# A change to a kernel

A Trainium2 kernel in raw Bass. Each change is traced through the code before it is run; then its result is given, and at the end why.

## The inputs

From the reference program:

~~~python
D_MODEL = 1024
BATCH = 1
SEQ = 512
DEPTH = 2
CHUNK = 64
MEM_LEN = 256
Q_BLOCK = 128
RMS_EPS = 1e-6
NEG_INF = -1e30
FOX_HEAD_DIM = 64
FOX_HEADS = (D_MODEL // 2) // FOX_HEAD_DIM
DIFF_QK_DIM = 64
DIFF_V_DIM = 2 * DIFF_QK_DIM
DIFF_HEADS = (D_MODEL // 2) // DIFF_V_DIM
ATTN_IN_WIDTH = 3 * FOX_HEADS * FOX_HEAD_DIM + FOX_HEADS + DIFF_HEADS * (4 * DIFF_QK_DIM + DIFF_V_DIM)
MLSTM_HEADS = 4
MLSTM_V_DIM = D_MODEL // MLSTM_HEADS
MLSTM_QK_DIM = MLSTM_V_DIM // 2
MLSTM_CONV = 4
MLSTM_IN_WIDTH = 2 * MLSTM_HEADS * MLSTM_QK_DIM + 2 * MLSTM_HEADS * MLSTM_V_DIM + 2 * MLSTM_HEADS
XATTN_HEADS = 4
XATTN_HEAD_DIM = D_MODEL // XATTN_HEADS
D_FF = 256 * math.ceil(8 * D_MODEL / 3 / 256)
FFN_CONV = 3
N_EVEN = (DEPTH + 1) // 2
N_ODD = DEPTH // 2
DEPTH_2 = 1
A_WIDTH = D_MODEL // 2
A_HEAD = 64
A_HEADS = A_WIDTH // A_HEAD
A_DECAY_RANK = 64
A_ICLR_RANK = 64
A_GATE_RANK = 128
GN_EPS = 64e-5
B_WIDTH = D_MODEL // 2
B_BLOCKS = 8
B_BLOCK = B_WIDTH // B_BLOCKS
def setup_inputs(seed=0):
    out = dict(first_inputs(seed))
    for name, value in second_inputs(seed + 1).items():
        if name != "x":
            out[name + "_2"] = value
    return out
def setup_inputs(seed=0):
    import zlib
    import numpy as np
    out = dict(_drawn_inputs(seed))
    spreads = {}
    factors = {'xattn_norm': 8.0,
     'mem_norm': 3.641,
     'diff_lk1': 4.104,
     'diff_lq2': 4.137,
     'mlstm_b_i': 62.53,
     'mlstm_head_norm': 3.059,
     'w2_2': 2.888,
     'a0_2': 3.747,
     'lnx_g_2': 8.0,
     'lnx_b_2': 18.074,
     'b_rgate_2': 26.23,
     'b_igate_2': 6.768,
     'b_rg_2': 8.49,
     'b_re_2': 10.85,
     'g_final_2': 9.606,
     'conv_b_2': 2.695,
     'g_ffn_2': 2.857,
     'b_ada_f_2': 3.122}
    for name, (base, spread) in spreads.items():
        noise = np.random.default_rng([zlib.crc32(name.encode()), seed]).standard_normal(out[name].shape)
        drawn = base * np.exp(spread * noise) if base else spread * noise
        out[name] = __import__('jax').numpy.asarray(drawn.astype(out[name].dtype))
    for name, factor in factors.items():
        out[name] = (out[name] * factor).astype(out[name].dtype)
    return out
~~~

## The kernel

This version passes the check below. Parts that the changes do not touch are left out, as marked.

~~~python
import math
from contextlib import ExitStack
import concourse.bass as bass
import numpy as np
from concourse import mybir
ACT = mybir.ActivationFunctionType
ALU = mybir.AluOpType
AX = mybir.AxisListType
F32 = mybir.dt.float32
F32R = mybir.dt.float32r
I32 = mybir.dt.int32
P = 128
T = 512
D = 1024
KT = D // P
# ... lines 16 to 47 left out
class WeightRing:
    def __init__(self, slots, slots_r, ready):
        self.slots, self.slots_r, self.ready, self.loads = slots, slots_r, ready, [0] * len(slots)
class Units:
    def __init__(self, ring, ap):
        self.ring, self.ap = ring, ap
        self.n, self.per, _, self.width = ap.shape
# ... lines 55 to 59 left out
    def load(self, sp, i, s):
        sp.dma_start(self.ring.slots[s][:, 0:self.width], self.ap[i, s]).then_inc(self.ring.ready[s], 16)
    def wait(self, pe, i, s):
        pe.wait_ge(self.ring.ready[s], 16 * (self.base[s] + 1) + 16 * i)
    def tile(self, s, k, m, w):
        return self.ring.slots[s][:, k * w + m * P:k * w + (m + 1) * P]
    def rows(self, s, k, w, c0, c1):
        return self.ring.slots[s][:, k * w + c0:k * w + c1]
# ... lines 68 to 73 left out
class Own:
    def __init__(self, eng, sem, i=0, per=0):
        self.eng, self.sem, self.base, self.n = eng, sem, i * per, 0
# ... lines 77 to 79 left out
    def wait(self):
        self.eng.wait_ge(self.sem, self.base + self.n)
class Core:
# ... lines 83 to 118 left out
    def clear(self, numbers):
        numbers = sorted(numbers)
        first = numbers[0]
        for a, b in zip(numbers, numbers[1:] + [None]):
            if b != a + 1:
                self.nc.gpsimd.sem_clear(range(first, a + 1))
                first = b
    def stage(self, ctx, tag):
        nc = self.nc
        sem = lambda name: self.flag(ctx, name)
        sb = lambda name, shape, dt=F32: ctx.enter_context(nc.sbuf_tensor(f"{tag}_{name}", shape, dt))
        return sem, sb
    def col(self, name, j=0, rows=P):
        c = self.where[name] + j
        return self.vecs[0:rows, c:c + 1]
    def cols(self, name, n, rows=P):
        c = self.where[name]
        return self.vecs[0:rows, c:c + n]
    def col_at(self, name, j, rows=P):
        return self.vecs[0:rows, bass.ds(j + self.where[name], 1)]
class Split:
    def __init__(self, hi, lo):
        self.hi, self.lo = hi, lo
    def cut(self, a, b):
        return Split(self.hi[:, a:b], self.lo[:, a:b])
def split_products(nc, out, left, right, first, last):
    nc.tensor.matmul(out, left.hi, right.hi, start=first, stop=False)
    nc.tensor.matmul(out, left.hi, right.lo, start=False, stop=False)
    return nc.tensor.matmul(out, left.lo, right.hi, start=False, stop=last)
def split_xn(g, lo):
    return [Split(g.xn_r[:, k, :], lo[1][:, k, :]) for k in range(KT)]
class Norm:
    def __init__(self, g, ctx, gain, shift=None, out=None, lo=None, early=False):
# ... lines 152 to 163 left out
        self.lo = None if lo is None else lo[0]
        if lo is not None:
            self.rounded, self.split_dve, self.split_pool = (g.flag(ctx, n) for n in ("rounded", "split_dve", "split_pool"))
            self.split = split_xn(g, lo)
# ... lines 168 to 183 left out
    def scalar_rest(self, act):
        g = self.g
        if self.lo is not None:
            for k in range(KT):
                act.wait_ge(self.scaled, k + 1)
                g.nc.scalar.activation(self.split[k].hi, self.lo[:, k, :], ACT.Copy).then_inc(self.rounded, 1)
# ... lines 190 to 212 left out
    def vector(self, dve):
# ... lines 214 to 218 left out
        if self.lo is not None:
            for k in range(KT):
                g.nc.vector.scalar_tensor_tensor(self.lo[:, k, :], g.x[:, k, :], self.gain[:, k:k + 1], self.rstd[:, :],
                                                 ALU.mult, ALU.mult).then_inc(self.scaled, 1)
                if k % 2:
                    dve.wait_ge(self.rounded, k)
                    g.nc.vector.tensor_tensor(self.split[k - 1].lo, self.lo[:, k - 1, :], self.split[k - 1].hi,
                                              ALU.subtract).then_inc(self.split_dve, 1)
# ... lines 227 to 230 left out
    def gpsimd(self, pool):
        for k in range(1, KT, 2):
            pool.wait_ge(self.rounded, k + 1)
            self.g.nc.gpsimd.tensor_tensor(self.split[k].lo, self.lo[:, k, :], self.split[k].hi, ALU.subtract).then_inc(self.split_pool, 1)
    def wait_tile(self, eng, k):
        eng.wait_ge((self.split_dve, self.split_pool)[k % 2], k // 2 + 1)
    def wait(self, eng):
        if self.lo is not None:
            eng.wait_ge(self.split_dve, KT // 2)
            eng.wait_ge(self.split_pool, KT // 2)
        else:
            eng.wait_ge(self.xn_ready, KT)
# ... lines 243 to 258 left out
def stage_setup(g, coming):
    nc = g.nc
    with ExitStack() as ctx:
# ... lines 262 to 266 left out
        step = g.flag(ctx, "step")
# ... lines 268 to 279 left out
        def _(pool):
            for t, value in ((g.ident, 0.0), (g.mean_all, 1.0 / D), (g.mean_256, 1.0 / 256), (g.mean_128, 1.0 / 128),
                             (g.ones, 1.0), (g.head_sum, 0.0), (g.causal, 0.0), (g.causal_T, 0.0), (g.chunked, 0.0)):
                nc.gpsimd.memset(t[:, :], value).then_inc(made, 1)
            for j, value in enumerate((RMS_EPS, 1e-12, 64e-5)):
# ... lines 285 to 311 left out
            nc.scalar.activation(g.std[:, :], g.bank[7][:, :], ACT.Sqrt, bias=g.eps[:, 0:1]).then_inc(std_ready, 1)
            act.wait_ge(dots_summed, 1)
            nc.scalar.activation(lam[:, :], g.bank[1][:, 0:2], ACT.Exp).then_inc(dots_exp, 1)
        @block.tensor
        def _(pe):
            pe.wait_ge(filled, 1)
            for k in range(KT):
                pe.wait_ge(squared, k + 1)
                nc.tensor.matmul(g.bank[7][:, :], g.mean_all[:, :], g.square[:, k % 2, :],
                                 start=(k == 0), stop=(k == KT - 1)).then_inc(summed, 1)
            pe.wait_ge(dots, 2)
            nc.tensor.matmul(g.bank[1][:, 0:2], g.ones[:, :], prod[:, :], start=True, stop=True).then_inc(dots_summed, 1)
        @block.vector
        def _(dve):
            dve.wait_ge(vecs_in, 16)
            for j in range(2):
                nc.vector.tensor_tensor(prod[:, j:j + 1], g.col("diff_l", 2 * j), g.col("diff_l", 2 * j + 1),
                                        ALU.mult).then_inc(dots, 1)
            own = Own(dve, step)
            dve.wait_ge(std_ready, 1)
            own.did(nc.vector.reciprocal(g.rstd[:, :], g.std[:, :]))
            dve.wait_ge(dots_exp, 1)
            own.did(nc.vector.scalar_tensor_tensor(g.neg_lam[:, :], lam[:, 1:2], -LAMBDA_INIT, lam[:, 0:1],
                                                   ALU.add, ALU.subtract))
def stage_dense_residual(g, units, coming, src, gate=None, columns=None):
    nc = g.nc
    units.begin()
    rounds = units.n
    with ExitStack() as ctx:
        sem, sb = g.stage(ctx, f"dense{units.base[0]}")
        w_rounded, s_rounded, w_split, s_split, used, done, read, passed = (
            sem(n) for n in ("w_rounded", "s_rounded", "w_split", "s_split", "used", "product_done", "bank_read", "passed"))
# ... lines 344 to 350 stand in the diff
                    k = 2 * i + b
                    step(i, b, k, slice(k, k + 1) if isinstance(i, int) else bass.ds(k, 1))
            both(0)
            if between:
                between(eng)
# ... lines 356 to 364 stand in the diff
                for b in range(2):
                    sp.wait_ge(w_split, 2 * i + b - 1)
                    units.load(sp, i, b)
                    for s in more[2 * b:2 * b + 2]:
                        beside.load(sp, i, s)
            if beside:
                places = range(beside.PLACES)
                beside.first_loads(sp)
                with sp.Fori(1, beside.rounds) as i:
                    both(i, places)
                for i in range(beside.rounds, rounds):
                    both(i, places[0:beside.n - beside.PLACES * i])
            else:
                with sp.Fori(1, rounds) as i:
                    both(i)
            sp.wait_ge(w_split, 2 * rounds)
# ... lines 381 to 412 stand in the diff
                if not last:
                    mm.then_inc(used, 1)
            steps(pe, step)
        @block.vector
        def _(dve):
# ... lines 418 to 425 stand in the diff
            for m in range(KT):
                dve.wait_ge(done, m + 1)
                here = g.x[:, m, :]
                if gate is None:
                    nc.vector.tensor_tensor(here, g.bank[m][:, :], here, ALU.add).then_inc(read, 1)
                else:
                    nc.vector.scalar_tensor_tensor(here, g.bank[m][:, :], gate[:, m:m + 1], here, ALU.mult, ALU.add).then_inc(read, 1)
            if beside:
                beside.end(dve)
FOX_UNITS = tuple(range(DIFF_HEADS, DIFF_HEADS + FOX_PAIRS))
UNITS = FOX_PAIRS + DIFF_HEADS
LOGITS = ((6, 0, ((3, 0),)), (7, 1, ((3, 0),)), (3, 0, ((2, 0), (0, 384))), (4, 1, ((2, 0), (0, 384))),
          (5, 0, ((1, 0),)), (2, 1, ((1, 0),)))
NLOG = len(LOGITS)
LOGITS_READ = {bank: n + 1 for n, (bank, _, _) in enumerate(LOGITS)}
PROJECTED = (3, 4, 5)
TURN_EVEN, TURN_ODD, VALUES, V_TURNED, HEAD_MEAN = 0, 1, 0, 1, 7
BLOCKS = (3, 2, 1, 0)
def stage_attention(g, units, coming):
    nc = g.nc
    units.begin()
    scale = HALF ** -0.5
    maps = [2 if u in FOX_UNITS else 1 for u in range(UNITS)]
    groups = [4 * sum(maps[:u]) for u in range(UNITS + 1)]
    heads_before = lambda u: min(u, DIFF_HEADS)
    place = lambda u: u - DIFF_HEADS if u in FOX_UNITS else FOX_PAIRS + u
    STARTS = (0, 32, 64, 96)
    K = STARTS[-1] + FOX_HEADS
    ROWS = (slice(0, 32 + FOX_HEADS), slice(HALF, K))
    with ExitStack() as ctx:
        sem, sb = g.stage(ctx, "attention")
# ... lines 457 to 460 left out
        values_done, mixed, step = sem("values_done"), sem("mixed"), sem("step")
# ... lines 462 to 467 left out
        w_rounded, w_split, passed = sem("w_rounded"), sem("w_split"), sem("passed")
        norm = Norm(g, ctx, g.cols("mix_norm0", KT), lo=two_names(nc, ctx, "attention_xn_lo", [P, KT, T]), early=True)
# ... lines 470 to 499 left out
        def _(pe):
            def project(u, j, tiles=range(KT)):
                if u == 0:
                    pe.wait_ge(w_split, j + 1)
                else:
                    if j == 0:
                        pe.wait_ge(w_split, u + 3)
# ... lines 507 to 512 left out
            def logits(u):
# ... lines 514 to 517 left out
                for one, two in zip(LOGITS[0::2], LOGITS[1::2]):
                    if one[0] == PROJECTED[2]:
                        pe.wait_ge(vT_ready, u + 1)
                    for n, (qb, c) in enumerate(one[2]):
                        keys = (qb + 1) * P
                        for bank, m, _ in (one, two):
                            half = slice(m * HALF, (m + 1) * HALF)
# ... lines 525 to 535 left out
            def values(u):
                for turned in (turned_even, turned_odd):
                    pe.wait_ge(turned, groups[u + 1] // 2)
                for kb in range(TT):
                    for m in range(maps[u]):
                        own = slice(m * HALF, (m + 1) * HALF) if u in FOX_UNITS else slice(0, P)
# ... lines 542 to 549 left out
            def turn(u, m):
# ... lines 551 to 553 left out
                for n, qb in enumerate(BLOCKS):
# ... lines 555 to 610 left out
        def _(act):
            def round_weights(u):
                units.wait(act, u // 2, u % 2)
                nc.scalar.activation(w[u % 2].hi, whole[u % 2], ACT.Copy).then_inc(w_rounded, 1)
            def read_queries(u):
                act.wait_ge(proj_done, 3 * u + 1)
                nc.scalar.activation(qT[:, :], g.bank[PROJECTED[0]][:, :], ACT.Copy, scale=scale).then_inc(q_ready, 1)
            def read_values(u):
                act.wait_ge(proj_done, 3 * u + 3)
                nc.scalar.activation(vT[:, :], g.bank[PROJECTED[2]][:, :], ACT.Copy).then_inc(vT_ready, 1)
            def exponentials(u):
                for j, (bank, m, places) in enumerate(LOGITS):
# ... lines 623 to 628 left out
            def turned(u, m):
                for n, qb in ((0, 3), (2, 1)):
                    act.wait_ge(turned_done, groups[u] + 4 * m + n + 1)
                    nc.scalar.activation(probs_T[:, m, 0:qb + 1, qb * P:(qb + 1) * P],
                                         g.bank[TURN_EVEN][:, 0:(qb + 1) * P].rearrange("p (a b) -> p a b", b=P),
                                         ACT.Copy).then_inc(turned_even, 1)
            def read_mixed(u):
                act.wait_ge(values_done, u + 1)
                nc.scalar.activation(g.mix[:, place(u), :], g.bank[VALUES][:, :], ACT.Copy).then_inc(mixed, 1)
# ... lines 638 to 645 left out
            nc.scalar.activation(w_forget.hi, g.cols("w_forget", KT * FOX_HEADS), ACT.Copy).then_inc(forget_rounded, 1)
            units.wait(act, 0, 0)
            nc.scalar.activation(first_part(w[0].hi, 0), first_part(whole[0], 0), ACT.Copy).then_inc(w_rounded, 1)
            norm.scalar_rest(act)
            for j in range(1, 3):
                nc.scalar.activation(first_part(w[0].hi, j), first_part(whole[0], j), ACT.Copy).then_inc(w_rounded, 1)
            act.wait_ge(mem_summed, 1)
            nc.scalar.activation(g.square[:, 1, 0:MEM], g.bank[0][:, 0:MEM], ACT.Sqrt, bias=g.eps[:, 0:1]).then_inc(mem_std, 1)
            for t, t_r in ((g.ident, eye_r), (g.causal, causal_r), (g.chunked, chunked_r)):
                mask = nc.scalar.activation(t_r[:, :], t[:, :], ACT.Copy)
# ... lines 656 to 662 left out
            nc.scalar.activation(F_r[:, :], g.bank[0][0:K, :], ACT.Copy).then_inc(sums_rounded, 1)
# ... lines 664 to 681 left out
        def _(pool):
            def rest(u):
                pool.wait_ge(w_rounded, u + 3)
                pool.sem_inc(passed, 1)
                nc.gpsimd.tensor_tensor(w[u % 2].lo, whole[u % 2], w[u % 2].hi, ALU.subtract).then_inc(w_split, 1)
            def first_rest(j):
                pool.wait_ge(w_rounded, j + 1)
                nc.gpsimd.tensor_tensor(first_part(w[0].lo, j), first_part(whole[0], j), first_part(w[0].hi, j), ALU.subtract)\
                  .then_inc(w_split, 1)
# ... lines 691 to 693 left out
            nc.gpsimd.tensor_tensor(w_forget.lo, g.cols("w_forget", KT * FOX_HEADS), w_forget.hi, ALU.subtract).then_inc(forget_split, 1)
# ... lines 695 to 705 left out
        def _(dve):
# ... lines 707 to 714 left out
            nc.vector.tensor_scalar(z[:, :], g.bank[6][0:FOX_HEADS, :], g.col("fox_bf", rows=FOX_HEADS), None, ALU.add).then_inc(gate_read, 1)
# ... lines 716 to 729 left out
            def split_sums():
                dve.wait_ge(sums_rounded, 1)
                for first in STARTS[1::2]:
                    low = slice(first, first + FOX_HEADS)
                    nc.vector.tensor_tensor(F_r[low, :], g.bank[0][low, :], F_r[low, :], ALU.subtract).then_inc(forget_ready, 1)
# ... lines 735 to 737 left out
            def maxima(u):
                for j, (bank, m, places) in enumerate(LOGITS):
# ... lines 740 to 789 left out
def stage_cross_attention(g, units, coming, layer):
    nc = g.nc
    units.begin()
    HD = D // X_HEADS
    KEY, VALUE, QUERY = range(3)
    scale = HD ** -0.5
    with ExitStack() as ctx:
        sem, sb = g.stage(ctx, f"cross{layer}")
        norm = Norm(g, ctx, g.cols(f"xattn_norm{layer}", KT), lo=two_names(nc, ctx, f"xattn{layer}_xn_lo", [P, KT, T]))
        mem_scaled, mem_rounded, mem_split = (sem(n) for n in ("mem_scaled", "mem_rounded", "mem_split"))
        w_rounded, w_split = [[sem(f"w_{what}{s}") for s in range(3)] for what in ("rounded", "split")]
        proj_done, q_ready, k_ready, v_ready, passed = (sem(n) for n in ("proj_done", "q_ready", "k_ready", "v_ready", "passed"))
# ... lines 802 to 815 left out
        def heads(eng, step):
            with eng.Fori(0, last - 1) as i:
# ... lines 818 to 829 left out
        def _(pe):
            def keys_values(i, first=False):
                keys(i)
                values(i, first)
            def keys(i):
                pe.wait_ge(w_split[KEY], i + 1)
# ... lines 836 to 840 left out
            def values(i, first=False):
                pe.wait_ge(w_split[VALUE], i + 1)
                if not first:
# ... lines 844 to 849 left out
            def queries(i, first=False):
                pe.wait_ge(w_split[QUERY], i + 1)
                for m in range(2):
                    for k in range(KT):
                        c = k * HD + m * P
                        if first and m == 0:
# ... lines 856 to 858 left out
            def step(i, later):
                pe.wait_ge(q_ready, 2 * i + 2)
                pe.wait_ge(k_ready, i + 1)
                pe.wait_ge(mixed, 2 * i + 1)
                for b in range(2):
                    for j in range(2):
                        qb = 2 * b + j
                        for m in range(2):
                            mm = nc.tensor.matmul(g.bank[4 + b][:, j * MEM:(j + 1) * MEM], qT[:, m, qb * P:(qb + 1) * P],
                                                  kT[:, m, :], start=(m == 0), stop=(m == 1))
                    mm.then_inc(logits_done, 1)
                if later:
                    keys_values(i + 1)
                    queries(i + 1)
                pe.wait_ge(p_ready, i + 1)
                for t in range(2):
                    for qb in range(TT):
                        mm = nc.tensor.transpose(g.bank[6 + t][:, qb * P:(qb + 1) * P], probs[:, qb, t * P:(t + 1) * P], g.ident[:, :])
                    mm.then_inc(turned_done, 1)
                pe.wait_ge(pT_ready, 2 * i + 2)
                pe.wait_ge(v_ready, i + 1)
                for m in range(2):
                    for t in range(2):
                        mm = nc.tensor.matmul(g.bank[4 + m][:, :], v[:, t, m * P:(m + 1) * P], probs_T[:, t, :],
                                              start=(t == 0), stop=(t == 1))
                    mm.then_inc(values_done, 1)
            pe.sem_inc(mixed, 1)
# ... lines 886 to 889 left out
            values(0, first=True)
            queries(0, first=True)
            heads(pe, step)
        @block.scalar
        def _(act):
            def round_weights(i, s):
                units.wait(act, i, s)
                nc.scalar.activation(w[s].hi, whole[s], ACT.Copy).then_inc(w_rounded[s], 1)
            def read_queries(i):
                for m in range(2):
                    act.wait_ge(proj_done, 4 * i + m + 3)
                    nc.scalar.activation(qT[:, m, :], g.bank[m][:, :], ACT.Copy, scale=scale).then_inc(q_ready, 1)
            def step(i, later):
                for b in range(2):
                    act.wait_ge(max_done, 2 * i + b + 1)
                    for j in range(2):
                        qb = 2 * b + j
                        e = nc.scalar.activation(probs[:, qb, :], g.bank[4 + b][:, j * MEM:(j + 1) * MEM], ACT.Exp,
                                                 bias=neg_max[:, qb:qb + 1], accum_out=total[:, qb:qb + 1])
                    e.then_inc(exp_done, 1)
                if later:
                    round_weights(i + 1, QUERY)
                    if later == 2:
                        round_weights(i + 2, KEY)
                        round_weights(i + 2, VALUE)
                    read_queries(i + 1)
                for m in range(2):
                    act.wait_ge(values_done, 2 * i + m + 1)
                    nc.scalar.activation(g.mix[:, bass.ds(2 * i + m, 1), :], g.bank[4 + m][:, :], ACT.Copy).then_inc(mixed, 1)
            round_weights(0, KEY)
            for k in range(KT):
                act.wait_ge(mem_scaled, k + 1)
                nc.scalar.activation(mem[k].hi, mem_lo[:, k, :], ACT.Copy).then_inc(mem_rounded, 1)
# ... lines 923 to 932 left out
        def _(pool):
            def rest(i, s):
                pool.wait_ge(w_rounded[s], i + 1)
                pool.sem_inc(passed, 1)
                nc.gpsimd.tensor_tensor(w[s].lo, whole[s], w[s].hi, ALU.subtract).then_inc(w_split[s], 1)
# ... lines 938 to 944 left out
        def _(dve):
            def rest(i):
                dve.wait_ge(w_rounded[QUERY], i + 1)
                nc.vector.tensor_tensor(w[QUERY].lo, whole[QUERY], w[QUERY].hi, ALU.subtract).then_inc(w_split[QUERY], 1)
# ... lines 949 to 954 left out
            def step(i, later):
                for b in range(2):
                    dve.wait_ge(logits_done, 2 * i + b + 1)
                    nc.vector.tensor_reduce(neg_max[:, 2 * b:2 * b + 2], g.bank[4 + b][:, :].rearrange("p (a b) -> p a b", b=MEM),
                                            AX.X, ALU.max, negate=True).then_inc(max_done, 1)
                dve.wait_ge(exp_done, 2 * i + 2)
                nc.vector.reciprocal(inv[:, :], total[:, :]).then_inc(inv_ready, 1)
                dve.wait_ge(inv_ready, i + 1)
                for qb in range(TT):
                    p = nc.vector.tensor_scalar(probs[:, qb, :], probs[:, qb, :], inv[:, qb:qb + 1], None, ALU.mult)
                p.then_inc(p_ready, 1)
                if later:
                    rest(i + 1)
                    read_keys(i + 1)
                for t in range(2):
                    dve.wait_ge(turned_done, 2 * i + t + 1)
                    nc.vector.tensor_copy(probs_T[:, t, :], g.bank[6 + t][:, :]).then_inc(pT_ready, 1)
                if later:
                    dve.wait_ge(values_done, 2 * i + 2)
                    read_values(i + 1)
# ... lines 975 to 977 left out
            for k in range(KT):
                dve.wait_ge(mem_rounded, k + 1)
                nc.vector.tensor_tensor(mem[k].lo, mem_lo[:, k, :], mem[k].hi, ALU.subtract).then_inc(mem_split, 1)
# ... lines 981 to 985 left out
def stage_ffn_up(g, units, coming, layer, h):
# ... lines 987 to 989 left out
    with ExitStack() as ctx:
        sem, sb = g.stage(ctx, f"up{layer}")
        y = sb("y", [P, 4, T])
        norm = Norm(g, ctx, g.cols(f"ffn_norm{layer}", KT), lo=two_names(nc, ctx, f"up{layer}_xn_lo", [P, KT, T]))
        done, now_done, tap1_done, conv_done, gelu_done, h_done = (
            sem(n) for n in ("product_done", "now_done", "tap1_done", "conv_done", "gelu_done", "h_done"))
        w_rounded, w_split, passed = (sem(n) for n in ("w_rounded", "w_split", "passed"))
# ... lines 997 to 1002 left out
        def _(sp):
            with sp.Fori(1, units.n) as i:
                for s in range(2):
                    sp.wait_ge(w_split, 2 * i + s - 1)
                    units.load(sp, i, s)
            sp.wait_ge(w_split, 2 * units.n)
            first_loads(sp, coming)
        @block.tensor
        def _(pe):
            norm.tensor(pe)
            with pe.Fori(0, units.n) as i:
                for b in range(4):
                    if b % 2 == 0:
                        pe.wait_ge(w_split, 2 * i + b // 2 + 1)
# ... lines 1017 to 1024 left out
        def _(act):
            act.sem_inc(h_done, 1)
            def round_weights(i, s):
                units.wait(act, i, s)
                nc.scalar.activation(w[s].hi, units.rows(s, 0, KT * W, 0, KT * W), ACT.Copy).then_inc(w_rounded, 1)
# ... lines 1030 to 1049 left out
        def _(pool):
            def rest(i, s):
                pool.wait_ge(w_rounded, 2 * i + s + 1)
                pool.sem_inc(passed, 1)
                nc.gpsimd.tensor_tensor(w[s].lo, units.rows(s, 0, KT * W, 0, KT * W), w[s].hi, ALU.subtract).then_inc(w_split, 1)
# ... lines 1055 to 1061 left out
        def _(dve):
            dve.sem_inc(conv_done, 4)
# ... lines 1064 to 1077 left out
def stage_mlstm(g, units, coming):
    nc = g.nc
    units.begin()
    H, VD, W = ML_HEADS, 2 * P, 2 * P
    scale = P ** -0.5
    with ExitStack() as ctx:
        sem, sb = g.stage(ctx, "mlstm")
        norm = Norm(g, ctx, g.cols("mix_norm1", KT), lo=two_names(nc, ctx, "mlstm_xn_lo", [P, KT, T]))
        w_rounded, w_split = [[sem(f"w_{what}{s}") for s in range(3)] for what in ("rounded", "split")]
        gate_rounded, gate_split, passed = (sem(n) for n in ("gate_rounded", "gate_split", "passed"))
# ... lines 1088 to 1093 left out
        squared, mean_done, std_ready, mixed, step = (sem(n) for n in ("head_squared", "mean_done", "head_std", "mixed", "step"))
        ig, G, top = sb("ig", [H, T]), sb("G", [H, T]), sb("top", [H, T])
        em = sb("em", [H, T])
        rows = sb("rows", [H, 2, T])
# ... lines 1098 to 1121 left out
        def _(pe):
            pe.sem_inc(h_ready, 1)
            pe.sem_inc(std_ready, 1)
            pe.sem_inc(p_ready, 1)
# ... lines 1126 to 1134 left out
            def head(i, first):
                pe.wait_ge(h_ready, 2 * i + 1)
                for j in range(2):
                    if j == 0:
                        pe.wait_ge(w_split[0], i + 1)
# ... lines 1140 to 1143 left out
                pe.wait_ge(w_split[1], i + 1)
# ... lines 1145 to 1157 left out
                pe.wait_ge(w_split[2], i + 1)
# ... lines 1159 to 1194 left out
        def _(act):
            act.sem_inc(mixed, 1)
            def round_weights(i, s):
                units.wait(act, i, s)
                nc.scalar.activation(w[s].hi, whole[s], ACT.Copy).then_inc(w_rounded[s], 1)
            nc.scalar.activation(w_gates.hi, g.cols("w_gates", KT * 2 * H), ACT.Copy).then_inc(gate_rounded, 1)
# ... lines 1201 to 1243 left out
        def _(pool):
            def rest(i, s):
                pool.wait_ge(w_rounded[s], i + 1)
                pool.sem_inc(passed, 1)
                nc.gpsimd.tensor_tensor(w[s].lo, whole[s], w[s].hi, ALU.subtract).then_inc(w_split[s], 1)
            pool.wait_ge(gate_rounded, 1)
            nc.gpsimd.tensor_tensor(w_gates.lo, g.cols("w_gates", KT * 2 * H), w_gates.hi, ALU.subtract).then_inc(gate_split, 1)
# ... lines 1251 to 1258 left out
        def _(dve):
# ... lines 1260 to 1276 left out
            nc.vector.tensor_tensor(G[:, :], ig[:, :], F, ALU.subtract).then_inc(G_ready, 1)
# ... lines 1278 to 1280 left out
            nc.vector.scalar_tensor_tensor(z, top[:, :], -1.0, F, ALU.mult, ALU.subtract).then_inc(neg_m_ready, 1)
# ... lines 1282 to 1347 left out
class Modulation:
    PLACES = 3
    def __init__(self, g, ctx, first, n):
        sem, sb = g.stage(ctx, f"modulation{first}")
        self.g, self.first, self.n, self.ap = g, first, n, g.A["modulation"]
        self.c_in, self.silu_ready, self.used, self.step = (sem(name) for name in ("c_in", "silu_ready", "weighed", "modulation_step"))
        self.ready = [sem(f"rows_ready{s}") for s in range(self.PLACES)]
        self.rounds = n // self.PLACES
        pair = lambda t, s: t[:, 2 * s:2 * s + 2, :].rearrange("p a n -> p (a n)")
        self.rows = [pair(g.mix, s) for s in range(self.PLACES)]
        self.c, self.product = pair(g.xn, 0), pair(g.xn, 1)
    def first_loads(self, sp):
        sp.dma_start(self.c, self.g.A["c_row"]).then_inc(self.c_in, 16)
        for s in range(self.PLACES):
            sp.dma_start(self.rows[s], self.ap[self.first + s]).then_inc(self.ready[s], 16)
    def load(self, sp, i, s):
        sp.wait_ge(self.used, self.PLACES * i + s - self.PLACES + 1)
        column = self.ap[bass.ds(self.PLACES * i + s + self.first, 1)]
        sp.dma_start(self.rows[s], column.rearrange("a p n -> (a p) n")).then_inc(self.ready[s], 16)
# ... lines 1367 to 1369 left out
    def vector(self, dve):
        g = self.g
        dve.wait_ge(self.silu_ready, 1)
        for j in range(self.n):
            dve.wait_ge(self.ready[j % self.PLACES], 16 * (j // self.PLACES) + 16)
            if j > 0:
                dve.wait_ge(self.used, j)
            g.nc.vector.scalar_tensor_tensor(self.product, self.rows[j % self.PLACES], 1.0, self.c, ALU.mult, ALU.mult,
                                             accum_out=g.mod[:, self.first + j:self.first + j + 1]).then_inc(self.used, 1)
# ... lines 1379 to 1404 left out
def stage_recurrent_in(g, rec, units, coming):
# ... lines 1406 to 1408 left out
    with ExitStack() as ctx:
        sem, sb = g.stage(ctx, "recurrent_in")
# ... lines 1411 to 1416 left out
        x_rounded, x_split, w_rounded, w_split, passed = (sem(n) for n in ("x_rounded", "x_split", "w_rounded", "w_split", "passed"))
        done, now_done, free, keep_ready, step = (sem(n) for n in ("product_done", "now_done", "bank_free", "keep_ready", "step"))
# ... lines 1419 to 1424 left out
        def _(sp):
            with sp.Fori(1, units.n) as i:
                for s in range(2):
                    sp.wait_ge(w_split, 2 * i + s - 1)
                    units.load(sp, i, s)
            sp.wait_ge(w_split, 2 * units.n)
            first_loads(sp, coming)
        @block.tensor
        def _(pe):
            norm.tensor(pe)
            with pe.Fori(0, units.n) as i:
                for b in range(4):
                    if b % 2 == 0:
                        pe.wait_ge(w_split, 2 * i + b // 2 + 1)
# ... lines 1439 to 1446 left out
        def _(act):
            def round_weights(i, s):
                units.wait(act, i, s)
                nc.scalar.activation(w[s].hi, whole[s], ACT.Copy).then_inc(w_rounded, 1)
# ... lines 1451 to 1454 left out
            for k in range(KT):
                act.wait_ge(norm.xn_ready, k + 1)
                nc.scalar.activation(xn[k].hi, g.xn[:, k, :], ACT.Copy).then_inc(x_rounded, 1)
# ... lines 1458 to 1478 left out
        def _(pool):
            def rest(i, s):
                pool.wait_ge(w_rounded, 2 * i + s + 1)
                pool.sem_inc(passed, 1)
                nc.gpsimd.tensor_tensor(w[s].lo, whole[s], w[s].hi, ALU.subtract).then_inc(w_split, 1)
# ... lines 1484 to 1487 left out
        def _(dve):
            nc.vector.tensor_scalar(rec.keep[:, :], g.cols("mu_rkv", 3 * AT), -1.0, 1.0, ALU.mult, ALU.add).then_inc(keep_ready, 1)
            nc.vector.scalar_tensor_tensor(small[0], lam, -1.0, lam, ALU.mult, ALU.max).then_inc(lam_abs, 1)
            dve.sem_inc(free, 4)
            norm.vector(dve)
            for k in range(KT):
                dve.wait_ge(x_rounded, k + 1)
                nc.vector.tensor_tensor(xn[k].lo, g.xn[:, k, :], xn[k].hi, ALU.subtract).then_inc(x_split, 1)
# ... lines 1496 to 1532 left out
def stage_recurrent_gates(g, rec, rw, units):
# ... lines 1534 to 1539 left out
    with ExitStack() as ctx:
        sem, sb = g.stage(ctx, "recurrent_gates")
# ... lines 1542 to 1545 left out
        squared, summed, sums_root, inv_ready, inv_wide, ones_ready, rates_ready, step = (
            sem(n) for n in ("squared", "summed", "sums_root", "inv_ready", "inv_wide", "ones_ready", "rates_ready", "step"))
# ... lines 1548 to 1562 left out
        def _(pe):
# ... lines 1564 to 1571 left out
            def up(n):
                _, _, weights, source, _, _ = ups[n]
# ... lines 1574 to 1577 left out
                nc.tensor.matmul(g.bank[RING[n % len(RING)]][:, :], weights, source, start=True, stop=True).then_inc(up_done, 1)
# ... lines 1579 to 1602 left out
            for m in range(AT):
                rows = slice(32 * m, 32 * m + 32)
                nc.tensor.matmul(g.bank[WIDE[m]][:, :], rec.to_heads[rows, :], inv[rows, :], start=True, stop=True).then_inc(inv_wide, 1)
# ... lines 1606 to 1644 left out
        def _(dve):
# ... lines 1646 to 1651 left out
            nc.vector.tensor_tensor(now_w[:, :, 0:P], now_w[:, :, 0:P], before_w[:, :, 0:P], ALU.subtract).then_inc(weights_scaled, 1)
# ... lines 1653 to 1659 left out
            nc.vector.tensor_tensor(now_w[:, :, P:W], now_w[:, :, P:W], before_w[:, :, P:W], ALU.subtract).then_inc(weights_scaled, 1)
# ... lines 1661 to 1697 left out
def stage_rwkv_chunks(g, rec, rw):
# ... lines 1699 to 1705 left out
    with ExitStack() as ctx:
        sem, sb = g.stage(ctx, "chunks")
# ... lines 1708 to 1740 left out
        s_added, s_ready, passed = sem("s_added"), sem("s_ready"), sem("passed")
# ... lines 1742 to 1751 left out
        def _(act):
            with act.Fori(0, ROUNDS) as i:
# ... lines 1754 to 1759 left out
                for p, w in enumerate(chunks):
                    act.wait_ge(w.pairs_done, 4 * i + 3)
                    nc.scalar.activation(w.bk.rearrange("p a b n -> p (a b n)"), g.bank[(2, 7)[p]][:, :], ACT.Copy).then_inc(w.tokens_read, 1)
                    act.wait_ge(w.pairs_done, 4 * i + 4)
                    nc.scalar.activation(w.vs, wide(3), ACT.Copy).then_inc(w.tokens_read, 1)
                for l in range(1, LEVELS):
                    for w in chunks:
                        act.wait_ge(w.w_done, LEVELS * i + l + 1)
                        nc.scalar.activation(w.Wt, wide(w.w_bank), ACT.Copy).then_inc(w.w_ready, 1)
                for p, w in enumerate(chunks):
                    act.wait_ge(w.rhs_done, i + 1)
                    nc.scalar.activation(w.rhs, wide(7), ACT.Copy).then_inc(w.rhs_ready, 1)
                    act.wait_ge(w.u_done, i + 1)
                    nc.scalar.activation(w.U, wide(4), ACT.Copy).then_inc(w.u_ready, 1)
                    act.wait_ge(w.y_done, i + 2)
                    nc.scalar.activation(now(rw.y, i, p), wide((5, 3)[p]), ACT.Copy).then_inc(w.y_ready, 1)
# ... lines 1776 to 1788 left out
        def _(dve):
            nc.vector.memset(S[0][:, :, :], 0.0).then_inc(s_added, 1)
            dve.sem_inc(s_ready, 1)
            for w in chunks:
                dve.sem_inc(w.y_done, 1)
                dve.sem_inc(w.y_ready, 1)
            with dve.Fori(0, ROUNDS) as i:
                for p, w in enumerate(chunks):
                    dve.wait_ge(s_ready, 2 * i + p)
                    nc.vector.tensor_tensor(w.dl, now(rw.L, i, p), now(rec.ell, i, p), ALU.subtract).then_inc(w.diff_ready, 1)
# ... lines 1799 to 1832 left out
        def _(pe):
# ... lines 1834 to 1838 left out
            with pe.Fori(0, ROUNDS) as i:
                for w in chunks:
                    pe.wait_ge(w.y_ready, i + 1)
                for p, w in enumerate(chunks):
# ... lines 1843 to 1845 left out
                    pe.sem_inc(passed, 1)
                    for j, left in enumerate((w.bt, w.kt)):
                        if p == 1:
                            pe.wait_ge(chunks[0].pairs_read, 2 * i + j + 1)
                            pe.sem_inc(passed, 1)
# ... lines 1851 to 1858 left out
                    if p == 1:
                        pe.wait_ge(chunks[0].tokens_read, 2 * i + 2)
                        pe.sem_inc(passed, 1)
                    product(3, lambda h, n: w.vt[h, n, :], lambda h, n: g.ident[h, h]).then_inc(w.pairs_done, 1)
                for p, w in enumerate(chunks):
# ... lines 1864 to 1867 left out
                    pe.sem_inc(passed, 1)
                    product(w.w_bank, lambda h, n: w.al[h, 0, n, :], lambda h, n: eye[h, :]).then_inc(w.w_done, 1)
                for l in range(1, LEVELS):
                    for w in chunks:
                        pe.wait_ge(w.level_ready, LEVELS * i + l + 1)
                        pe.wait_ge(w.inverse_step, steps * i + 2 * l)
                        pe.sem_inc(passed, 1)
                        product(w.w_bank, lambda h, n: w.al[h, l, n, :], lambda h, n: w.M[h, n, :]).then_inc(w.w_done, 1)
                    for w in chunks:
                        pe.wait_ge(w.w_ready, (LEVELS - 1) * i + l)
                        pe.sem_inc(passed, 1)
# ... lines 1879 to 1881 left out
                for p, w in enumerate(chunks):
# ... lines 1883 to 1885 left out
                    pe.sem_inc(passed, 1)
# ... lines 1887 to 1894 left out
                    pe.sem_inc(passed, 1)
                    product(4, lambda h, n: w.MT[h, n, :], lambda h, n: w.rhs[h, n, :]).then_inc(w.u_done, 1)
                    pe.wait_ge(w.u_ready, i + 1)
                    pe.sem_inc(passed, 1)
# ... lines 1899 to 1911 left out
def stage_rwkv_finish(g, rec, rw, coming):
# ... lines 1913 to 1915 left out
    with ExitStack() as ctx:
        sem, sb = g.stage(ctx, "finish")
        rk_ready, bonus_done, mean_done, centred, squared, var_done, std_ready, inv_ready, inv_wide, step = (
            sem(n) for n in ("rk_ready", "bonus_done", "mean_done", "centred", "squared", "var_done", "std_ready", "inv_ready", "inv_wide", "step"))
# ... lines 1920 to 1957 left out
        def _(pe):
# ... lines 1959 to 1969 left out
            for m in range(AT):
                rows = slice(32 * m, 32 * m + 32)
                nc.tensor.matmul(g.bank[WIDE[m]][:, :], rec.to_heads[rows, :], inv[rows, :], start=True, stop=True).then_inc(inv_wide, 1)
def stage_merge(g, units, coming, merged):
# ... lines 1974 to 1976 left out
    with ExitStack() as ctx:
        sem, sb = g.stage(ctx, "merge")
        done, gated, read, merged_done, step = (sem(n) for n in ("product_done", "gated", "read", "merged_done", "step"))
        sig = sb("sig", [P, 4, T])
        x_rounded, x_split, passed = sem("x_rounded"), sem("x_split"), sem("passed")
        w_rounded, w_split = [sem(f"w_rounded{s}") for s in range(3)], [sem(f"w_split{s}") for s in range(3)]
# ... lines 1983 to 1998 left out
        def _(pe):
            pe.sem_inc(gated, 1)
            pe.sem_inc(read, 1)
            with pe.Fori(0, units.n) as i:
                pe.wait_ge(gated, 4 * i + 1)
                for b in range(4):
                    if b % 2 == 0:
                        pe.wait_ge(w_split[b // 2], i + 1)
# ... lines 2007 to 2012 left out
                pe.wait_ge(w_split[2], i + 1)
# ... lines 2014 to 2023 left out
        def _(act):
            act.sem_inc(merged_done, 1)
            def round_weights(i, s):
                units.wait(act, i, s)
                nc.scalar.activation(w[s].hi, whole[s], ACT.Copy).then_inc(w_rounded[s], 1)
            def step(i, later):
                act.wait_ge(merged_done, 2 * i + 1)
                for b in range(4):
                    act.wait_ge(done, 8 * i + b + 1)
                    nc.scalar.activation(sig[:, b, :], g.bank[b][:, :], ACT.Sigmoid).then_inc(gated, 1)
                    if b == 1:
                        round_weights(i, 2)
                    if b % 2 == 1 and later:
                        round_weights(i + 1, b // 2)
            round_weights(0, 0)
            for j, (x, halves) in enumerate(inputs):
                nc.scalar.activation(halves.hi, x, ACT.Copy).then_inc(x_rounded, 1)
# ... lines 2041 to 2076 left out
        sem = lambda name: ctx.enter_context(nc.semaphore(f"moe_{name}"))
# ... lines 2078 to 2082 left out
        self.rows = dram("moe_rows", T)
# ... lines 2084 to 2099 left out
def stage_router(g, moe):
    nc = g.nc
    LOGITS = GROUPS + EXPERTS
    with ExitStack() as ctx:
        sem, sb = g.stage(ctx, "router")
        norm = Norm(g, ctx, g.gains[:, 1, :], g.mod[:, 24:24 + KT])
        turned, row_read, stored, logits_done, step, to_exp, exp_done = (
            sem(n) for n in ("turned", "row_read", "stored", "logits_done", "step", "to_exp", "exp_done"))
# ... lines 2108 to 2110 left out
        rows = g.mix[:, :, :].rearrange("p (t h) n -> p t (h n)", h=2)
        logits = sb("logits", [P, TT, LOGITS])
        top, first, total = sb("top", [P, TT]), sb("first", [P, TT]), sb("total", [P, TT])
# ... lines 2114 to 2132 left out
        which = sb("which", [P, MORE])
# ... lines 2134 to 2282 left out
def stage_experts(g, moe, out_ap):
# ... lines 2284 to 2287 left out
    with ExitStack() as ctx:
        sem, sb = g.stage(ctx, "experts")
        cleared, passed = sem("cleared"), sem("passed")
# ... lines 2291 to 2296 left out
        rows = [t.rearrange("p a n -> p (a n)") for t in (g.mix[:, 0:2, :], g.mix[:, 2:4, :], g.square[:, :, :], g.stds[:, :, :])]
# ... lines 2298 to 2611 left out
def lay_out_second(v, a, table):
# ... lines 2613 to 2630 left out
    first = by_partition(side(v["w1_2"][0], v["a1_2"][0], v["g1_2"][0]))
# ... lines 2632 to 2707 left out
~~~

## The check

Each version is built for the chip and then run in the instruction-level simulator with its race detector on. The run must end, and the outputs must be finite and agree with the reference within bounds. A version can fail by a data race, a semaphore race, a deadlock, NaN or inf, wrong values, a read of memory that it has not written, or a refusal by the build. The simulator fills memory that was never written with NaN and refuses most reads of bytes that still belong to an earlier tile. The race detector takes semaphore waits and drains, with what follows from them, as order. Queue order serves between TensorE's matmuls and transposes, except in the row-tile case below; on another engine it does not order a compute instruction's write after an earlier compute instruction's read, whatever the distance. It also counts as data races, when nothing orders them, two engines on one PSUM bank and 32-partition quadrant, reads included; two matmuls from different row tiles of one tiling mode into one bank and quadrant; and two Pool instructions in which different Q7 cores both read or both write the same 16 partitions, the cores being counted from each operand's start partition. A wait on an engine's compute instruction covers its earlier compute instructions. Most reads of SBUF or PSUM bytes last written under another tensor's name are refused, padding included.

## Change 1, to the kernel above

~~~diff
--- before.py
+++ after.py
@@ -344,7 +344,11 @@
         w = [Split(sb(f"w_hi{b}", [P, D], F32R), sb(f"w_lo{b}", [P, D], F32R)) for b in range(2)]
         s = [Split(sb(f"s_hi{b}", [P, T], F32R), sb(f"s_lo{b}", [P, T], F32R)) for b in range(2)]
         beside = Modulation(g, ctx, *columns) if columns else None
+        w_first, w_first_rounded, s_first = sem("w_first"), sem("w_first_rounded"), sem("s_first")
+        PIECES = ((0, 2 * P), (2 * P, D))
         block = ctx.enter_context(nc.Block())
+        def source(tile):
+            return src[:, tile, :].rearrange("p a n -> p (a n)")
         def steps(eng, step, between=None):
             def both(i):
                 for b in range(2):
@@ -356,9 +360,8 @@
             with eng.Fori(1, rounds - 1) as i:
                 both(i)
             both(rounds - 1)
-        def rest_of_source(eng, b, tile):
-            eng.tensor_tensor(s[b].lo[:, :], src[:, tile, :].rearrange("p a n -> p (a n)"), s[b].hi[:, :],
-                              ALU.subtract).then_inc(s_split, 1)
+        def rest_of_source(eng, b, tile, ready):
+            eng.tensor_tensor(s[b].lo[:, :], source(tile), s[b].hi[:, :], ALU.subtract).then_inc(ready, 1)
         @block.sync
         def _(sp):
             def both(i, more=()):
@@ -381,32 +384,59 @@
             first_loads(sp, coming)
         @block.scalar
         def _(act):
+            def round_source(b, tile):
+                nc.scalar.activation(s[b].hi[:, :], source(tile), ACT.Copy).then_inc(s_rounded, 1)
             def step(i, b, k, tile):
                 if not isinstance(i, int) or i > 0:
                     act.wait_ge(used, k - 1)
-                units.wait(act, i, b)
-                nc.scalar.activation(w[b].hi[:, :], units.rows(b, 0, D, 0, D), ACT.Copy).then_inc(w_rounded, 1)
-                nc.scalar.activation(s[b].hi[:, :], src[:, tile, :].rearrange("p a n -> p (a n)"), ACT.Copy).then_inc(s_rounded, 1)
+                if isinstance(i, int) and k == 0:
+                    round_source(b, tile)
+                    units.wait(act, i, b)
+                    for c0, c1 in PIECES:
+                        nc.scalar.activation(w[b].hi[:, c0:c1], units.rows(b, 0, D, c0, c1), ACT.Copy).then_inc(w_first_rounded, 1)
+                    act.sem_inc(w_rounded, 1)
+                elif beside:
+                    round_source(b, tile)
+                    units.wait(act, i, b)
+                    nc.scalar.activation(w[b].hi[:, :], units.rows(b, 0, D, 0, D), ACT.Copy).then_inc(w_rounded, 1)
+                else:
+                    units.wait(act, i, b)
+                    nc.scalar.activation(w[b].hi[:, :], units.rows(b, 0, D, 0, D), ACT.Copy).then_inc(w_rounded, 1)
+                    round_source(b, tile)
             steps(act, step, beside.scalar if beside else None)
         @block.gpsimd
         def _(pool):
             def step(i, b, k, tile):
-                pool.wait_ge(w_rounded, k + 1)
-                pool.sem_inc(passed, 1)
-                nc.gpsimd.tensor_tensor(w[b].lo[:, :], units.rows(b, 0, D, 0, D), w[b].hi[:, :], ALU.subtract).then_inc(w_split, 1)
-                if beside:
+                first = isinstance(i, int) and k == 0
+                if beside and not first:
                     pool.wait_ge(s_rounded, k + 1)
                     pool.sem_inc(passed, 1)
-                    rest_of_source(nc.gpsimd, b, tile)
+                    rest_of_source(nc.gpsimd, b, tile, s_split)
+                if first:
+                    for n, (c0, c1) in enumerate(PIECES):
+                        pool.wait_ge(w_first_rounded, n + 1)
+                        nc.gpsimd.tensor_tensor(w[b].lo[:, c0:c1], units.rows(b, 0, D, c0, c1), w[b].hi[:, c0:c1],
+                                                ALU.subtract).then_inc(w_first, 1)
+                    pool.wait_ge(w_first, len(PIECES))
+                    pool.sem_inc(w_split, 1)
+                else:
+                    pool.wait_ge(w_rounded, k + 1)
+                    pool.sem_inc(passed, 1)
+                    nc.gpsimd.tensor_tensor(w[b].lo[:, :], units.rows(b, 0, D, 0, D), w[b].hi[:, :], ALU.subtract).then_inc(w_split, 1)
             steps(pool, step)
         @block.tensor
         def _(pe):
             def step(i, b, k, tile):
                 first = isinstance(i, int) and k == 0
                 last = isinstance(i, int) and k == 2 * rounds - 1
-                pe.wait_ge(w_split, k + 1)
-                pe.wait_ge(s_split, k + 1)
+                if first:
+                    pe.wait_ge(s_first, 1)
+                else:
+                    pe.wait_ge(s_split, k)
+                    pe.wait_ge(w_split, k + 1)
                 for m in range(KT):
+                    if first and m * P in (c0 for c0, _ in PIECES):
+                        pe.wait_ge(w_first, [c0 for c0, _ in PIECES].index(m * P) + 1)
                     mm = split_products(nc, g.bank[m][:, :], w[b].cut(m * P, (m + 1) * P), Split(s[b].hi[:, :], s[b].lo[:, :]), first, last)
                     if last:
                         mm.then_inc(done, 1)
@@ -418,8 +448,9 @@
             def step(i, b, k, tile):
                 dve.wait_ge(s_rounded, k + 1)
                 dve.sem_inc(passed, 1)
-                rest_of_source(nc.vector, b, tile)
+                rest_of_source(nc.vector, b, tile, s_first if isinstance(i, int) and k == 0 else s_split)
             if beside:
+                step(0, 0, 0, slice(0, 1))
                 beside.vector(dve)
             else:
                 steps(dve, step)
~~~

### Trace

1. The diff, hunk by hunk.
- Hunk 1: three new semaphores, `w_first`, `w_first_rounded`, `s_first`; `PIECES = ((0, 256), (256, 1024))`; a helper `source(tile)`. No new SBUF.
- Hunk 2: `rest_of_source` takes the semaphore to raise.
- Hunk 3, scalar: for k = 0 the source is rounded first and the weight in two pieces, then `act.sem_inc(w_rounded, 1)`. With `beside`, source precedes weight; otherwise the old order stays.
- Hunk 3, gpsimd: with `beside`, the source remainder moves ahead of the weight remainder and is skipped for k = 0. The k = 0 weight remainder goes in two pieces on `w_first`, then `pool.sem_inc(w_split, 1)`.
- Hunk 3, tensor: k = 0 waits on `s_first`, then on `w_first` at m = 0 and m = 2. Other steps wait for `s_split` ≥ k and `w_split` ≥ k + 1.
- Hunk 4, vector: k = 0 raises `s_first`; with `beside`, DVE now does that one step before `beside.vector`.

2. Does `first` select exactly one step? `both(0)` passes the int 0, with k = 0 for b = 0 and k = 1 for b = 1. Inside `Fori` the index is not an int, and `both(rounds - 1)` gives k = 2·rounds − 2 and 2·rounds − 1. The four tests on `isinstance(i, int) and k == 0` therefore all pick step (0, 0), and agree.

3. `s_split` is now raised only by steps k ≥ 1, by DVE without `beside` and by Pool with it. After step k its value is k. PE waits `pe.wait_ge(s_split, k)`: 1 at k = 1, 2 at k = 2, 2·rounds − 1 at the last step, which is the total. Each wait is met only once the named step has finished, and no printed line waits for the old total. The counts close.

4. `w_rounded` gets 1 from `act.sem_inc`, then 1 per activation for k ≥ 1. Can the early increment release Pool too soon? The PSUM page of the Trainium skill warns that a sequencer increment may fire while earlier engine work is in flight. At k = 0 Pool does not wait on `w_rounded`; it waits `w_first_rounded` ≥ 1 and ≥ 2, attached to the activations. At k = 1 it waits for 2, which needs both the bare increment and step 1's activation; at k = 2 it waits for 3. No subset of increments meets a wait early.

5. `w_split` gets 1 from `pool.sem_inc(w_split, 1)`. Does that hide an unfinished subtraction? The line before is `pool.wait_ge(w_first, len(PIECES))`, a wait on Pool's own two completions, so the increment follows both. Step 1's subtraction is issued after that increment and raises 2. SP at i = 1, b = 0 waits `w_split` ≥ 1 before loading slot 0. Pool has then read both pieces of that slot, having waited for both Act readings, so slot 0 has no reader left. For b = 1 SP waits for 2, step 1's completion. The final wait, 2·rounds, equals 1 + (2·rounds − 1).

6. The pieces against the matmuls. Piece 0 covers columns 0 to 255, which `w[b].cut(m * P, (m + 1) * P)` reads for m = 0, 1; piece 1 covers m = 2 to 7. The test `m * P in (c0 ...)` is true at m = 0 (index 0, wait 1) and m = 2 (index 1, wait 2), with a fresh generator each time. `units.rows(b, 0, D, c0, c1)` is slot columns c0 to c1, matching the destination slices. Each `w_first` increment follows the corresponding Act write of `hi`, so PE sees both halves written. All increments of `w_first` come from Pool, one instruction each, and a wait on the later covers the earlier.

7. Source at k = 0. Act writes `s[0].hi` and raises `s_rounded` to 1; DVE waits for 1, writes `s[0].lo`, raises `s_first`; PE waits for 1. That orders both `hi` and `lo` before the first matmul. The operands are the SBUF ones already used by DVE without `beside`, with F32R output, full partitions and start partition 0, so the call is legal. Taking `src` ahead of `units.wait` loses nothing visible: that wait concerns the DMA into the weight slot, and `src` is not in the ring.

8. Reuse at k = 2 with `beside`. Could Pool overwrite `s[0].lo`, last written by DVE, while PE reads it? Act waits `used` ≥ 1, which is step 0's last matmul, then rounds `s[0].hi` and raises `s_rounded` to 3. Pool waits for 3 before `rest_of_source`. The chain DVE → `s_first` → PE → `used` → Act → Pool orders both the earlier write and the reads. For `w[0].hi` and `.lo`, PE passed `w_first` ≥ 2 before `used` rose, so Pool's reads of `hi` at step 0 are covered as well. At a middle step, k = 4, `used` ≥ 3 covers step 2 in the same way, since PE waited `s_split` ≥ 2 and `w_split` ≥ 3 there. At the last step k = 2·rounds − 1, `used` ≥ k − 1 needs the steps up to k − 3 plus one, that is steps 0 to k − 2, all of which are not `last` and raise it.

9. Is there a cycle in the changed order? Act at k = 0 first needs nothing for the source, then its loaded weight. Pool and DVE wait only for those. With `beside`, Act at k = 1 produces source then weight, and Pool consumes source then weight. Act enters `beside.scalar` only after both of round 0's roundings. DVE does its step before `beside.vector`, needing only `s_rounded` ≥ 1, so it cannot depend on the modulation. Without `beside`, Pool needs only weights and DVE only sources. The body of `beside.scalar` is left out, but its position among Act's steps is unchanged. No cycle appears.

10. Pool against Pool: the two pieces write different columns and all operands begin at partition 0, so each Q7 core keeps its own 16 partitions. The GPSIMD page's warning concerns partitions written by a different core; here none are. The dropped `pool.sem_inc(passed, 1)` on the first branch removes no wait, since no printed line waits on `passed`.

11. DVE's new write beside the modulation: `s[0].lo` is its own `sb` tensor, while `Modulation` uses `g.mix`, `g.xn` and `g.mod`. Overlap of `src` with the modulation rows would depend on call sites left out; the old Act and Pool reads of every source tile had the same exposure, with DMA loads already in flight, and the new DVE read is of tile 0 at the very start. The semaphore additions total three, freed with the stage context.

12. Arithmetic is unchanged: the same three products, `start` on each bank at k = 0 and `stop` at the last step. The riskiest new access is the piecewise read of `w[0]` by PE before the whole tile is split. It closes on `pe.wait_ge(w_first, ... + 1)` at m = 0 and m = 2. The bare increment of `w_split` closes on `pool.wait_ge(w_first, len(PIECES))`. The forecast is a pass, with the remaining doubt in lines left out.

Verdict before the run: it passes the check (chance of passing: 88 in 100).

### Result

The version passed the check. It also gave the right result on a Trainium2 chip.

## Why change 1 passed

A near version failed with a semaphore race:

~~~text
SemaphoreRace: Pool (I-4495) increments semaphore 244:s_split from 1 to 2 and is not ordered after PE (I-4551)'s wait for it >= 1, which can be met by DVE (I-4724) (incremented it to 1) and also by this update: on hardware the wait may pass after either.
~~~

From that version to this one:

~~~diff
--- before.py
+++ after.py
@@ -345,5 +345,5 @@
         s = [Split(sb(f"s_hi{b}", [P, T], F32R), sb(f"s_lo{b}", [P, T], F32R)) for b in range(2)]
         beside = Modulation(g, ctx, *columns) if columns else None
-        w_first, w_first_rounded = sem("w_first"), sem("w_first_rounded")
+        w_first, w_first_rounded, s_first = sem("w_first"), sem("w_first_rounded"), sem("s_first")
         PIECES = ((0, 2 * P), (2 * P, D))
         block = ctx.enter_context(nc.Block())
@@ -361,6 +361,6 @@
                 both(i)
             both(rounds - 1)
-        def rest_of_source(eng, b, tile):
-            eng.tensor_tensor(s[b].lo[:, :], source(tile), s[b].hi[:, :], ALU.subtract).then_inc(s_split, 1)
+        def rest_of_source(eng, b, tile, ready):
+            eng.tensor_tensor(s[b].lo[:, :], source(tile), s[b].hi[:, :], ALU.subtract).then_inc(ready, 1)
         @block.sync
         def _(sp):
@@ -412,5 +412,5 @@
                     pool.wait_ge(s_rounded, k + 1)
                     pool.sem_inc(passed, 1)
-                    rest_of_source(nc.gpsimd, b, tile)
+                    rest_of_source(nc.gpsimd, b, tile, s_split)
                 if first:
                     for n, (c0, c1) in enumerate(PIECES):
@@ -430,6 +430,8 @@
                 first = isinstance(i, int) and k == 0
                 last = isinstance(i, int) and k == 2 * rounds - 1
-                pe.wait_ge(s_split, k + 1)
-                if not first:
+                if first:
+                    pe.wait_ge(s_first, 1)
+                else:
+                    pe.wait_ge(s_split, k)
                     pe.wait_ge(w_split, k + 1)
                 for m in range(KT):
@@ -447,5 +449,5 @@
                 dve.wait_ge(s_rounded, k + 1)
                 dve.sem_inc(passed, 1)
-                rest_of_source(nc.vector, b, tile)
+                rest_of_source(nc.vector, b, tile, s_first if isinstance(i, int) and k == 0 else s_split)
             if beside:
                 step(0, 0, 0, slice(0, 1))
~~~

The place most easily broken is the remainder of the source with `beside`. DVE makes it for step 0 (`step(0, 0, 0, slice(0, 1))`) and Pool for every later step. Nothing orders Pool's step 1 after DVE's step 0: Act rounds step 1's source without waiting on `used`, and Pool's waits up to there (`w_first_rounded`, `w_first`, `s_rounded`) are met by Act and by Pool itself, never by DVE.

In the near version both engines raised `s_split`, and PE's first wait was `pe.wait_ge(s_split, k + 1)`, that is 1. The message says that this wait can be met by DVE (I-4724) or by Pool (I-4495). Had Pool's increment come first, PE could have read `s[0].lo` before DVE wrote it.

The new lines give DVE's step 0 its own `s_first`; PE waits `pe.wait_ge(s_first, 1)` there and `pe.wait_ge(s_split, k)` afterwards. With `beside`, every `s_split` increment is then Pool's; without it, every one is DVE's. So each value has one meaning: `s_split` ≥ k says step k is done.

The deciding rule, that a wait must not be satisfiable by another engine's unordered increment, comes from the message. The kernel before the change kept to it by letting Pool alone do the remainders with `beside`.

The trace in hindsight. The forecast was right. Step 3 decided it: `s_split` is "raised only by steps k ≥ 1, by DVE without `beside` and by Pool with it". That is the single-producer fact that closes the race, but the step used it for counting and never asked whether Pool's step 1 could stand in for DVE's step 0. Step 12 then called the piecewise read of `w[0]` the riskiest access; the near version's run shows a race on `s_split`.

Step 9 rested on the left-out body of `beside.scalar`, and step 11 on left-out call sites for `src`. The pass settles both for the simulator, and the chip run gave the right result.

To carry over. When one step of a shared counter's work moves to another engine, check whether the remaining engine's increment can satisfy the wait meant for the moved step. Count which engine supplies each value, as well as the total.
